# A change to a kernel

A Trainium2 kernel in Tile. Each change is traced through the code before it is run; then its result is given, and at the end why.

## The inputs

From the reference program:

~~~python
D_MODEL = 1024
BATCH = 1
SEQ = 256
DEPTH = 2
DEC_BATCH = 8
DEC_SEQ = 1
PAST_LEN = 1024
PAGE_SIZE = 128
N_A_LAYERS = DEPTH // 2
N_B_LAYERS = DEPTH - N_A_LAYERS
SSM_GROUP = 16
N_SSM_GROUPS = D_MODEL // SSM_GROUP
SSM_STATE = 64
DT_MIN = 1e-3
DT_MAX = 1e-1
DIL_WINDOWS = (128, 512, 2048)
DIL_RATES = (1, 4, 16)
N_DIL = 3
HEADS_PER_GROUP = 8
HEAD_DIM = 64
ATTN_WIDTH = HEADS_PER_GROUP * HEAD_DIM
D_FF = 2816
EPS = 1e-6
NEG = -1e30
kernel_name = 'yoco_s5_dilated_alibi_macaron'
~~~

The reference program's inputs, by name, type and shape:

~~~text
x_prompt: float32 [1, 256, 1024]
x_sample: float32 [8, 1, 1024]
state_ssm_re: float32 [1, 8, 64, 64]
state_ssm_im: float32 [1, 8, 64, 64]
cache_kv_w128: float32 [8, 128, 2, 8, 64]
cache_kv_w512: float32 [8, 512, 2, 8, 64]
cache_kv_w2048: float32 [8, 1024, 2, 8, 64]
norm_ffn1: float32 [2, 1024]
ffn1_w_in: float32 [2, 1024, 5632]
ffn1_w_out: float32 [2, 2816, 1024]
norm_mix: float32 [2, 1024]
norm_ffn2: float32 [2, 1024]
ffn2_w_in: float32 [2, 1024, 5632]
ffn2_w_out: float32 [2, 2816, 1024]
norm_kv: float32 [1024]
norm_final: float32 [1024]
ssm_log_dt: float32 [1, 64]
ssm_lambda_re: float32 [1, 64, 64]
ssm_lambda_im: float32 [1, 64, 64]
ssm_b_re: float32 [1, 64, 64, 16]
ssm_b_im: float32 [1, 64, 64, 16]
ssm_c_re: float32 [1, 64, 16, 64]
ssm_c_im: float32 [1, 64, 16, 64]
ssm_d: float32 [1, 64, 16]
glu_w: float32 [1, 1024, 2048]
glu_b: float32 [1, 2048]
attn_w_q: float32 [1, 1024, 1536]
attn_w_kv: float32 [1024, 3072]
attn_w_o: float32 [1, 512, 1024]
~~~

## The kernel

This version passes the check below. Parts that the changes do not touch are left out, as marked.

~~~python
import math
import numpy as np
import concourse.bass as bass
from concourse import mybir
F32 = mybir.dt.float32
F32R = mybir.dt.float32r
I32 = mybir.dt.int32
AF = mybir.ActivationFunctionType
ALU = mybir.AluOpType
AX = mybir.AxisListType
PSUM = bass.MemoryType.PSUM
P = 128
KC = 8
NPR = 256
NS = 8
N = NPR + NS
HC = 22
GP = 32
EPS = 1e-6
DIL = (1, 4, 16)
NCACHE = (128, 128, 64)
NKEY = (129, 129, 65)
THIRDS = ((0, 8), (8, 15), (15, 22))
KVQ = (('k', 0), ('q', 0), ('k', 1), ('q', 1), ('q', 2), ('k', 2), ('k', 3), ('q', 3), ('v', 0), ('v', 1), ('v', 2), ('v', 3))
PARTS = ((5.5, 'scores', 0, 1), (5.5, 'sample_q', 0), (6, 'scores', 0, 0), (6.5, 'probs', 0, 0), (7.5, 'norms', 0, 0),
         (8, 'probs', 0, 1), (8, 'sample_scores', 0, 1), (8, 'sample_scores', 0, 0), (8.5, 'turn', 0, 0, 0),
         (9, 'turn', 0, 0, 2), (9, 'load_k', 1), (10, 'norms', 0, 1), (10.5, 'turn', 0, 1, 0), (10.5, 'turn', 0, 0, 1),
         (11.5, 'scores', 1, 0), (12, 'probs', 1, 0), (12, 'turn', 0, 1, 2), (12.5, 'norms', 1, 0), (13, 'turn', 0, 1, 1),
         (13.5, 'scores', 1, 1), (13.5, 'probs', 1, 1), (13.5, 'sample_q', 1), (14, 'sample_scores', 1, 0),
         (14, 'sample_scores', 1, 1), (14, 'load_k', 2), (15, 'norms', 1, 1), (15.5, 'turn', 1, 1, 0),
         (15.5, 'turn', 1, 1, 1), (15.5, 'turn', 1, 0, 0), (16.5, 'turn', 1, 0, 2), (17.5, 'turn', 1, 1, 2),
         (18, 'scores', 2, 1), (18.5, 'probs', 2, 1), (18.5, 'sample_q', 2), (19, 'turn', 1, 0, 1), (19.5, 'scores', 2, 0),
         (20, 'sample_scores', 2, 1), (20, 'norms', 2, 1), (20, 'sample_scores', 2, 0), (20.5, 'load_k', 3),
         (21, 'probs', 2, 0), (23, 'norms', 2, 0), (24, 'turn', 2, 0, 0), (24, 'turn', 2, 0, 1), (24, 'sample_q', 3),
         (24.5, 'turn', 2, 0, 2), (24.5, 'scores', 3, 0), (25, 'sample_scores', 3, 1), (25, 'probs', 3, 0),
         (25, 'sample_scores', 3, 0), (25, 'turn', 2, 1, 0), (26, 'turn', 2, 1, 1), (26, 'turn', 2, 1, 2),
         (26, 'scores', 3, 1), (26, 'probs', 3, 1), (26, 'tokens', 0, 0), (26.5, 'tokens', 0, 1), (27, 'norms', 3, 0),
         (27.5, 'tokens', 0, 2), (27.5, 'sample_probs'), (28, 'sample_norms'), (28, 'values', 0), (28.5, 'tokens', 1, 0),
         (28.5, 'turn', 3, 0, 0), (28.5, 'sample_turn', 0), (28.5, 'turn', 3, 0, 2), (29, 'sample_new'),
         (29.5, 'sample_turn', 1), (29.5, 'sample_values', 0), (30, 'tokens', 1, 1), (30, 'load_v', 1, 1),
         (30.5, 'tokens', 1, 2), (31, 'norms', 3, 1), (31.5, 'turn', 3, 1, 0), (31.5, 'high'), (31.5, 'turn', 3, 0, 1),
         (32, 'turn', 3, 1, 1), (32, 'tokens', 2, 0), (32.5, 'values', 1), (33, 'sample_values', 1), (33, 'tokens', 2, 2),
         (33.5, 'tokens', 2, 1), (33.5, 'high'), (34, 'high'), (34.5, 'sample_out', 0, 1, 2), (34.5, 'tokens', 3, 0),
         (35, 'values', 2), (36, 'high'), (36.5, 'tokens', 3, 1), (37, 'turn', 3, 1, 2), (37.5, 'sample_out', 3),
         (37.5, 'tokens', 3, 2), (38, 'values', 3))
WO = 3
POOL_LOWS = (2, 3, 5, 6, 7, 8, 9, 12, 14, 17, 22, 23, 25, 28, 29, 30, 31, 33, 36, 37, 39, 40, 42)
PARAM_STEPS = 12
WARM0 = 12
NBLK = 4 * (2 * HC * KC + HC * KC) + 16 * KC + 12 * KC + 24 * KC + 8 * 4
def weight_plan():
    plan = []
    def ffn(which, layer):
        for a, b in THIRDS:
            for i in range(a, b):
                for c in (i, HC + i):
                    plan.append((which + "_w_in", layer, [(k, c) for k in range(KC)]))
            for o in range(KC):
                plan.append((which + "_w_out", layer, [(k, o) for k in range(a, b)]))
    ffn("ffn1", 0)
    for k in range(0, KC, 2):
        plan.append(("glu_w", 0, [(k + i, c) for i in range(2) for c in (0, 8, 1, 9)]))
    for o in range(2, KC):
        for c in (o, 8 + o):
            plan.append(("glu_w", 0, [(k, c) for k in range(KC)]))
    ffn("ffn2", 0)
    ffn("ffn1", 1)
    for kind, j in KVQ:
        for g in range(3):
            c = 4 * g + j if kind == "q" else 8 * g + (4 if kind == "v" else 0) + j
            plan.append(("attn_w_q" if kind == "q" else "attn_w_kv", 0, [(k, c) for k in range(KC)]))
    for o in range(0, KC, 2):
# ... lines 73 to 75 left out
class Program:
    def __init__(self, tc, I, O):
        self.tc, self.nc, self.I, self.O = tc, tc.nc, I, O
# ... lines 79 to 92 left out
    def name(self, s):
        self.uid += 1
        return f"{s}_{self.uid}"
    def T(self, pool, shape, tag, dt=F32, bufs=1):
        return pool.tile(list(shape), dt, tag=tag, name=self.name(tag), bufs=bufs)
    def bank(self, tag):
        return self.ps.tile([P, 512], F32, tag=tag, bufs=self.psb[tag], name=self.name(tag))
    def ts(self, out, a, s1, op0, s2=None, op1=None, eng=None):
        e = eng or self.nc.vector
        if op1 is None:
            e.tensor_scalar(out=out, in0=a, scalar1=s1, scalar2=None, op0=op0)
        else:
            e.tensor_scalar(out=out, in0=a, scalar1=s1, scalar2=s2, op0=op0, op1=op1)
    def stt(self, out, a, s, b, op0, op1):
        self.nc.vector.scalar_tensor_tensor(out=out, in0=a, scalar=s, in1=b, op0=op0, op1=op1)
    def tt(self, out, a, b, op, eng=None):
        (eng or self.nc.vector).tensor_tensor(out=out, in0=a, in1=b, op=op)
    def mul(self, out, a, b, eng=None):
        self.tt(out, a, b, ALU.mult, eng)
    def add(self, out, a, b, eng=None):
        self.tt(out, a, b, ALU.add, eng)
    def sub(self, out, a, b, eng=None):
        self.tt(out, a, b, ALU.subtract, eng)
    def load(self):
        n = len(self.raws)
        if n == len(self.plan):
            return
        m = len(self.plan[n][2])
        raw = self.T(self.wp, [P, 1024], "wraw", bufs=3)
        src = self.I["w"][self.woff * P * P:(self.woff + m) * P * P]
        self.nc.sync.dma_start(raw[:, :m * P], src.rearrange("(p f) -> p f", p=P))
        self.woff += m
        self.raws.append(raw)
    def high(self):
        n = len(self.conv)
        if n == len(self.plan):
            return
        m = len(self.plan[n][2]) * P
        if self.plan[n][0] == "attn_w_o":
            x = self.T(self.kv, [P, 2, 1024], "vc", F32R, bufs=4)
# ... lines 133 to 139 left out
    def low(self, n=None):
        while self.todo and (n is None or n > 0):
            self.sub(*self.todo.pop(0), eng=self.nc.gpsimd if self.lows in self.pool_lows else None)
            self.load()
            self.lows += 1
            n = None if n is None else n - 1
    def slab(self, name, layer, blocks, ahead=0):
        n = self.used
        assert self.plan[n] == (name, layer, blocks), (self.plan[n], name, layer, blocks)
        self.used += 1
        self.low(n + 1 - self.lows - ahead)
        return self.conv[n]
    def mm3(self, out, blk, act, first, last):
        nc = self.nc
        wh, wl = blk
        ah, al = act
        nc.tensor.matmul(out, wh, ah, start=first, stop=False)
        nc.tensor.matmul(out, wh, al, start=False, stop=False)
        nc.tensor.matmul(out, wl, ah, start=False, stop=last)
    def block(self, name, layer, c, acts, k0=0, tag="mm"):
        w = self.slab(name, layer, [(k0 + k, c) for k in range(len(acts))])
        pt = self.bank(tag)
        for k, a in enumerate(acts):
            self.mm3(pt[:, :N], w[k], a, k == 0, k == len(acts) - 1)
        self.high()
        return pt
    def pair(self, specs, acts, tag="mm", between=None, at=0):
        n = len(acts)
        mm = self.nc.tensor.matmul
        ws = [self.slab(name, layer, [(k0 + k, c) for k in range(n)], i) for i, (name, layer, c, k0) in enumerate(specs)]
        pts = [self.bank(tag)[:, :N] for _ in specs]
        for pt, w in zip(pts, ws):
            for k in range(n - 1):
                mm(pt, w[k][0], acts[k][0], start=(k == 0), stop=False)
                mm(pt, w[k][0], acts[k][1], start=False, stop=False)
        for pt, w in zip(pts, ws):
            for k in range(n - 1):
                mm(pt, w[k][1], acts[k][0], start=False, stop=False)
                if between is not None and pt is pts[at // 8] and k == at % 8:
                    between()
            self.mm3(pt, w[n - 1], acts[n - 1], False, True)
            self.high()
        return pts
    def flush(self):
        for fn in self.due:
            fn()
        self.due = []
    def split(self, pool, tag, src, scale=None, mid=None):
# ... lines 188 to 195 left out
        else:
            nc.scalar.activation(hi, src, AF.Copy, scale=scale)
            self.due.append(lambda: self.stt(lo, src, scale, hi.bitcast(F32), ALU.mult, ALU.subtract))
        return hi, lo
    def square(self, c, tag="sq"):
        nc = self.nc
        if c == 0:
            self.ss = [self.T(self.wk, [P, N], "ss")]
            nc.scalar.activation(self.ss[0], self.h[0], AF.Square)
            return
        sq = self.T(self.wk, [P, N], tag, bufs=1 if tag == "sq" else 2)
        if c == KC - 1:
            self.mul(sq, self.h[c], self.h[c])
            self.ss.append(sq)
        else:
            nc.scalar.activation(sq, self.h[c], AF.Square)
            self.add(self.ss[0], self.ss[0], sq, nc.gpsimd)
    def rsqrt(self, r, v, n, mid=None):
        m = n // 2
        cut = (slice(0, m), slice(m, n))
        a = self.T(self.wk, [P, n], "t1", bufs=2)
        b = self.T(self.wk, [P, n], "t2", bufs=2)
        def both(fn):
            for c in cut:
                fn(r[:, c], v[:, c], a[:, c], b[:, c])
        both(lambda r, v, a, b: self.ts(r.bitcast(I32), v.bitcast(I32), -0.5, ALU.mult, float(0x5F3759DF), ALU.add))
        both(lambda r, v, a, b: self.mul(a, r, r))
        both(lambda r, v, a, b: self.mul(a, a, v))
        both(lambda r, v, a, b: self.stt(b, a, -10.0 / 3.0, a, ALU.add, ALU.mult))
        if mid is not None:
            mid()
        both(lambda r, v, a, b: self.stt(r, b, 5.0, r, ALU.add, ALU.mult))
        both(lambda r, v, a, b: self.mul(a, r, r))
        both(lambda r, v, a, b: self.stt(a, a, -0.5 * 0.375 ** 3, v, ALU.mult, ALU.mult))
        both(lambda r, v, a, b: self.stt(r, a, 1.5 * 0.375, r, ALU.add, ALU.mult))
    def stat(self):
        pt = self.bank("aux")
        n = len(self.ss)
        for i, x in enumerate(self.ss):
            w = self.ones if x.dtype == F32R else self.ones.bitcast(F32)
            self.nc.tensor.matmul(pt[:, :N], w, x, start=(i == 0), stop=(i == n - 1))
        return pt
    def total(self):
        ss, sq = self.ss
        self.stt(ss, ss, KC * EPS, sq, ALU.add, ALU.add)
        self.ss = [ss]
    def parts(self):
        ss, sq = self.ss
        hi = self.T(self.wk, [P, N], "t1", F32R, bufs=2)
        lo = self.T(self.wk, [P, N], "t2", F32R, bufs=2)
        self.stt(hi, ss, KC * EPS, sq, ALU.add, ALU.add)
        self.total()
        self.sub(lo, ss, hi.bitcast(F32))
        self.ss = [hi, lo]
    def norm(self, tag="r", pool=None, pt=None, mid=None):
        if pt is None:
            pt = self.stat()
        r = self.T(pool or self.wk, [P, N], tag)
        self.rsqrt(r, pt[:, :N], N, mid)
        return r
    def hg(self, c, which, tag="hg"):
        g = self.gains[:, which, c:c + 1]
        return self.split(self.act, f"{tag}{c}", self.h[c], g)
# ... lines 259 to 315 left out
    def build(self):
        tc, nc, I = self.tc, self.nc, self.I
        self.psb = {"mm": 4, "aux": 4}
        with (
            tc.tile_pool(name="const", bufs=1) as self.cp,
            tc.tile_pool(name="weights", bufs=1) as self.wp,
            tc.tile_pool(name="acts", bufs=1) as self.act,
            tc.tile_pool(name="work", bufs=1) as self.wk,
            tc.tile_pool(name="ps", bufs=1, space=PSUM) as self.ps,
            tc.manual_schedule(),
        ):
            nc.scalar.preload_act_table(AF.Silu)
            self.gains = self.cp.tile([P, 8, KC], F32, name="gains")
            self.hx = [self.act.tile([P, KC // 2, N], F32, name=f"h{k}") for k in range(2)]
            self.h = [self.hx[c // 4][:, c % 4] for c in range(KC)]
            def load_x(c):
                nc.sync.dma_start(self.hx[c // 4][:, c % 4:c % 4 + 2], I["x"][:, c:c + 2])
            self.ones = self.cp.tile([P, P], F32R, name="ones")
# ... lines 334 to 336 left out
            self.ident = self.cp.tile([P, P], F32, name="ident")
            with tc.tile_pool(name="s5", bufs=1) as self.s5:
                self.prm = self.s5.tile([P, 3, GP], F32, name="prm")
# ... lines 340 to 358 left out
                def square(c):
                    nc.scalar.activation(sq[c], self.h[c], AF.Square)
                def add(a, b):
                    self.add(sq[a], sq[a], sq[b])
# ... lines 363 to 384 left out
                def post(o):
                    self.square(o)
                    if o in (2, 3):
                        self.s5_up(o - 2)
# ... lines 389 to 393 left out
            with tc.tile_pool(name="kvp", bufs=1) as self.kv:
                def post(o):
                    self.square(o)
                    nxt.append(self.hg(o, 3))
                def fill():
                    for _ in range(4):
                        yield
                    for o in range(KC):
                        yield
                        kvt.append(self.split(self.kv, f"hkv{o}", self.h[o], self.gains[:, 4, o:o + 1]))
                        yield
                        self.flush()
                    while True:
                        yield
                        self.fetch(1)
                def norm(**k):
                    self.rkv = self.norm("rkv", self.kv, **k)
                    return self.rkv
                self.ffn("ffn2", 0, hg, post, self.norm)
                hg, nxt2 = nxt, []
                def post(o):
                    self.square(o)
                    nxt2.append(self.hg(o, 5))
# ... lines 417 to 419 left out
            def post(o):
                self.square(o)
                if o == 0:
                    self.ts(self.ss[0], self.ss[0], KC * EPS, ALU.add, eng=nc.gpsimd)
                nc.scalar.activation(self.h[o], self.h[o], AF.Copy, scale=self.gains[:, 7, o:o + 1])
# ... lines 425 to 431 left out
    def s5_load(self):
        nc, I, s5 = self.nc, self.I, self.s5
        self.G = [s5.tile([P, GP, 4, 32], F32, name=f"G{j}") for j in range(2)]
        self.Tm = s5.tile([P, GP, 4, 32], F32, name="Tm")
        self.glub = s5.tile([P, 16], F32, name="glub")
        nc.sync.dma_start(self.glub, I["glub"])
        self.s0 = s5.tile([P, 2, GP, NS], F32, name="s0")
        nc.sync.dma_start(self.s0, I["s0"])
        self.fins = s5.tile([P, 2, GP, NS], F32, name="fins")
        self.inj = [s5.tile([P, GP, P], F32, name=f"inj{j}") for j in range(2)]
        self.rot = [s5.tile([P, GP, 64], F32, name=f"rot{j}") for j in range(2)]
        self.fin = s5.tile([P, 2, GP], F32, name="fin")
        self.ap = [s5.tile([P, GP, 5], F32, name=f"ap{j}") for j in range(2)]
        self.mag4 = s5.tile([P, GP], F32, name="mag4")
        self.ur = [None] * KC
    def fma(self, out, a, s, b, op0, op1, eng):
        self.ts(out, a, s, op0, eng=eng)
        self.tt(out, out, b, op1, eng)
# ... lines 450 to 459 left out
        self.ts(c, c, 1.0, ALU.add, eng=e)
        self.ts(a.bitcast(I32), b, 127.0, ALU.add, 8388608.0, ALU.mult, e)
        self.mul(out, c, a, e)
    def wrap(self, y, x, shift, add, tmp, e):
        C1, C2, C3 = 6.28125, 1.93500518798828125e-3, 3.01991598195675e-7
        k, z = tmp
        self.ts(k, x, 1.0 / (2 * math.pi), ALU.mult, shift, ALU.add, e)
        self.ts(k, k, 12582912.0, ALU.add, eng=e)
        self.ts(k, k, -12582912.0, ALU.add, eng=e)
        self.fma(y, k, -C1, x, ALU.mult, ALU.add, e)
        self.fma(z, k, -C2, y, ALU.mult, ALU.add, e)
        self.fma(y, k, -C3, z, ALU.mult, ALU.add, e)
        if add:
            self.ts(y, y, add, ALU.add, eng=e)
        self.ts(y, y, -3.1415925, ALU.max, 3.1415925, ALU.min, e)
    def cmul(self, o, a, b, t, eng=None):
        self.mul(t[0], a[0], b[0], eng)
        self.mul(t[1], a[1], b[1], eng)
        self.sub(o[0], t[0], t[1], eng)
        self.mul(t[0], a[0], b[1], eng)
        self.mul(t[1], a[1], b[0], eng)
        self.add(o[1], t[0], t[1], eng)
    def s5_build(self):
        nc, I, s5 = self.nc, self.I, self.s5
        pg = nc.gpsimd
        sm = lambda n: s5.tile([P, GP], F32, name=self.name(n))
# ... lines 486 to 525 left out
        self.ccs = s5.tile([P, 2, GP], F32, name="ccs")
# ... lines 527 to 531 left out
        nap = s5.tile([P, GP, 5], F32, name="nap")
        self.ts(nap, ap[1], -1.0, ALU.mult, eng=pg)
        src = {}
        def fetch(c, *names):
            for n in names if c < KC else ():
                src[n] = self.T(s5, {"br": [P, 2, 4, 4, 16], "bc": [P, 4, 4, 16]}[n], n)
                nc.sync.dma_start(src[n], I[n][c])
        self.ts(self.glub, self.glub, 0.5, ALU.mult, eng=pg)
        fetch(0, "br", "bc")
        for _ in range(PARAM_STEPS):
# ... lines 542 to 581 left out
        dd = s5.tile([P, KC, 32], F32, name="dd")
# ... lines 583 to 646 left out
        def spread(c):
            m = matrices(c) if c < KC else iter(())
            g = lags(c - 1) if c else iter(())
            for n in range(5):
                next(m, None)
                next(g, None)
                if n == 4:
                    next(rots, None)
                yield
        for c in range(KC + 1):
            yield from spread(c)
        for _ in rots:
# ... lines 659 to 662 left out
    def s5_up(self, c):
        nc = self.nc
        h, g = self.h[c], self.gains[:, 1, c:c + 1]
        up = self.upk[c % 4]
        e = (lambda out, x: nc.scalar.activation(out, x, AF.Copy, scale=g)) if c > 3 else (
            lambda out, x: self.ts(out, x, g, ALU.mult))
        e(up[:, :, 8:72], h[:, :NPR].rearrange("p (m s) -> p s m", s=4))
        e(up[:, 0, 0:8], h[:, NPR:])
        e(up[:, 3, 72:80], h[:, NPR:])
    def s5_sel(self, c, tag):
        nc, up = self.nc, self.upk[c % 4]
        pt = self.selb[c] = self.bank(tag)
        for j in range(4):
            for s in range(4):
                nc.tensor.matmul(pt[32 * s:32 * s + 32, j * 80:j * 80 + 80], self.ident[:, 32 * j:32 * j + 32],
                                 up[:, s], start=True, stop=True, tile_position=(0, 32 * s))
    def s5_scale(self, c, rr):
        u = self.ur[c] = self.T(self.act, [P, 4, 80], f"hg{c}h")
        self.mul(u, self.selb.pop(c)[:, :320].rearrange("p (a b) -> p a b", b=80),
                 rr[:, None, :].to_broadcast([P, 4, 80]))
    def s5_mixer(self):
# ... lines 684 to 687 left out
        for c in range(2):
            self.s5_sel(c, "mm")
        pt = self.bank("aux")
        for s in range(4):
            for c0, cols in ((8, lambda z: z[:, :NPR].rearrange("p (m s) -> p s m", s=4)[:, s]),
                             (0, lambda z: z[:, NPR:]), (72, lambda z: z[:, NPR:])):
                n = 64 if c0 == 8 else 8
                out = pt[32 * s:32 * s + 32, c0:c0 + n]
                nc.tensor.matmul(out, self.ones.bitcast(F32)[:, 0:32], cols(self.ss[0]), start=True, stop=True,
                                 tile_position=(0, 32 * s))
        for c in range(2, 6):
            self.s5_up(c)
        for c in (2, 3, 4, 5):
            self.s5_sel(c, "mm" if c < 4 else "aux")
        self.s5_up(6)
        self.s5_up(7)
        rr = s5.tile([P, 80], F32, name="rr")
        self.rsqrt(rr, pt[:, :80], 80)
        NB = 2
# ... lines 707 to 712 left out
        def stage_v(c):
            u = self.ur[c]
            st[c] = v = [self.bank("mm" if c in (1, 3) else "aux") for _ in range(2)]
            for o in range(2):
                for j in range(4):
                    nc.tensor.matmul(v[o][:, j * 72:j * 72 + 72], self.inj[o][:, 4 * c + j], u[:, j, 8:80],
                                     start=True, stop=True)
        def stage_m(c):
            v = [z[:, :288].rearrange("p (a b) -> p a b", b=72) for z in st.pop(c)]
            gs = slice(4 * c, 4 * c + 4)
            C, S = rot[0][:, gs], rot[1][:, gs]
            tmp = [self.T(wk, [P, 4, 64], tag, bufs=1 + (tag[0] == "t")) for tag in ("t1", "t2", "t1", ("r", "ss")[c % 2])]
            self.mul(tmp[0], v[0][:, :, 0:64], C)
            self.mul(tmp[3], v[0][:, :, 0:64], S)
            self.mul(tmp[2], v[1][:, :, 0:64], C)
            self.mul(tmp[1], v[1][:, :, 0:64], S)
            e = pg if c else nc.vector
            self.add(tmp[0], tmp[0], tmp[1], e)
            self.sub(tmp[2], tmp[2], tmp[3], e)
# ... lines 732 to 735 left out
        def stage_x(c):
            tmp = st.pop(c)
            z = self.T(s5, [P, 2, 4, 64], "A")
            for o in range(2):
                nc.vector.tensor_tensor_scan(
                    out=z[:, o].rearrange("p a b -> p (a b)"), data0=dec.rearrange("p a b -> p (a b)"),
                    data1=tmp[2 * o].rearrange("p a b -> p (a b)"), initial=0.0, op0=ALU.mult, op1=ALU.add)
            gs = slice(4 * c, 4 * c + 4)
            C, S = rot[0][:, gs], rot[1][:, gs]
            if c < 2:
# ... lines 746 to 751 left out
            for o in range(2):
                nc.scalar.copy(x[o][:, :, 0:8], self.s0[:, o, gs])
            self.mul(xr, z[:, 0], C)
            self.mul(xi, z[:, 0], S, pg)
# ... lines 756 to 762 left out
        def stage_y(c):
            x, u = st.pop(c), self.ur[c]
            yp = self.bank("aux")
            for s in range(4):
                c0 = 0 if s == 0 else 8
                for k in range(3):
                    for j in range(4):
# ... lines 770 to 772 left out
                        else:
                            w, a = self.G[k - 1][:, g, s], x[k - 1][:, j, c0:72]
                        nc.tensor.matmul(yp[32 * j:32 * j + 32, s * 72 + c0:s * 72 + 72], w, a,
                                         start=(k == 0), stop=(k == 2), tile_position=(0, 32 * j))
            y = self.T(wk, [P, N], "sq")
# ... lines 778 to 781 left out
        def stage_g(c, i):
            if i == 0:
                if c == 0:
                    glu.extend(self.bank("mm") for _ in range(2 * NB))
                if c % 2 == 0:
                    self.gw = self.slab("glu_w", 0, cols(c))
            w = self.gw[4 * (c % 2):4 * (c % 2) + 4]
            self.mm3(glu[i][:, :N], w[i], acc[c], c == 0, c == KC - 1)
            if i == 2 * NB - 1 and c % 2:
                self.high()
        def gate(o, pv, pz):
            t1 = self.T(wk, [P, N], "t1", bufs=2)
            t2 = self.T(wk, [P, N], "t2", bufs=2)
            nc.scalar.activation(t2, pz[:, :N], AF.Tanh, bias=self.glub[:, 8 + o:9 + o], scale=0.5)
            nc.scalar.activation(t1, pv[:, :N], AF.Identity, bias=self.glub[:, o:o + 1], scale=0.5)
            return t1, t2
        def out(o, t1, t2):
            self.stt(t1, t2, 1.0, t1, ALU.add, ALU.mult)
            self.add(self.h[o], self.h[o], t1)
            self.square(o)
            hg.append(self.hg(o, 2))
            if o < KC - 1:
                self.low()
            self.flush()
# ... lines 806 to 843 left out
                    stage_g(0, i)
        nc.sync.dma_start(self.O["sp"], self.fin)
        nc.sync.dma_start(self.O["ss"], self.fins)
        specs = lambda o: [("glu_w", 0, o), ("glu_w", 0, 8 + o)]
        w7 = self.gw
        w = self.slab("glu_w", 0, [(k, 2) for k in range(KC)])
        p2 = [self.bank("aux")]
        for k in range(KC - 1):
            self.mm3(p2[0][:, :N], w[k], acc[k], k == 0, False)
        for i in range(2 * NB):
            self.mm3(glu[i][:, :N], w7[4 + i], acc[7], False, True)
        t0 = gate(0, glu[0], glu[1])
        self.high()
        self.mm3(p2[0][:, :N], w[7], acc[7], False, True)
        t1 = gate(1, glu[2], glu[3])
        self.high()
        out(0, *t0)
        p2.append(self.block(*specs(2)[1], acc, tag="aux"))
        out(1, *t1)
        out(2, *gate(2, *p2))
        for o in range(3, KC):
            ps = [self.block(*s, acc) for s in specs(o)]
            self.low(1)
            out(o, *gate(o, *ps))
        return hg
    def attn_load(self):
        nc, I, kv = self.nc, self.I, self.kv
        self.bias = kv.tile([P, 1152], F32, name="bias")
        nc.sync.dma_start(self.bias, I["bias"])
        self.sbias = kv.tile([P, 323], F32, name="sbias")
        nc.sync.dma_start(self.sbias, I["sbias"])
        self.dmask = kv.tile([P, 8, 64], F32, name="dmask")
        nc.sync.dma_start(self.dmask, I["dmask"])
        self.sel = kv.tile([P, 4], F32, name="sel")
        nc.sync.dma_start(self.sel, I["sel"])
        self.SS = [kv.tile([P, 323], F32, name=f"SS{q}") for q in range(2)]
        self.vs = kv.tile([P, 4, 3, NS], F32, name="vs")
        self.pn = kv.tile([P, 4, 3, NS], F32, name="pn")
        self.pr = kv.tile([P, 2, 3, 4], F32, name="pr")
        self.kc = {}
        self.vc = {}
        self.loads = []
        self.load_k(0)
        self.v2 = None
        for q in range(2):
            for i in range(3):
                if q == 0 or i != 1:
                    self.load_v(q, i)
    def fetch(self, n):
        for _ in range(min(n, len(self.loads))):
            self.loads.pop(0)()
    def load_k(self, j):
        def load(q, g):
            t = self.T(self.kv, [P, 4, NKEY[g]], f"kc{g}", bufs=2)
            self.nc.sync.dma_start(t, self.I[f"kc{g}"][j, q])
            self.kc[j, q, g] = t
        for q in range(2):
            for g in range(3):
                self.loads.append(lambda q=q, g=g: load(q, g))
    def load_v(self, q, i):
        def load(b):
            if b == 0:
                if i < 2 or q == 0:
                    v = self.T(self.kv, [P, 4, 512], "vc", bufs=4)
                    if i == 2:
                        self.v2 = v
                self.vc[q, i] = self.v2[64 * q:64 * q + 64] if i == 2 else v
            self.nc.sync.dma_start(self.vc[q, i][:, b:b + 2], self.I[f"vc{i}"][:, 4 * q + b:4 * q + b + 2])
        for b in (0, 2):
            self.loads.append(lambda b=b: load(b))
    def kvq(self, kind, g, j, acts, t, mid):
        nc, kv = self.nc, self.kv
        if kind == "q":
            pt = self.block("attn_w_q", 0, 4 * g + j, acts)
            x = self.T(self.act, [P, N], f"hid{4 + g}{'hl'[j % 2]}")
            self.stt(x, pt[:, :N], 0.125, self.rq, ALU.mult, ALU.mult)
            t[kind, g] = x
            mid()
# ... lines 922 to 935 left out
        self.low()
    def tokens(self, j, g, t):
        nc = self.nc
        x = t["v", g]
        vt = self.T(self.kv, [P, 2, P], f"vt{g}", bufs=2)
        z = self.bank("aux")
        for k in range(2):
            nc.tensor.transpose(z[:, k * P:(k + 1) * P], x[:, k * P:(k + 1) * P], self.ident)
        nc.scalar.copy(vt, z[:, :256].rearrange("p (a b) -> p a b", b=P))
        t["vt", g] = vt
    def sample_q(self, j, t):
        nc, kv = self.nc, self.kv
        qb = t["qb"] = self.T(kv, [P, 3, NS, 32], "qb")
        nc.gpsimd.memset(qb, 0.0)
        for g in range(3):
            for k in range(2):
                ps_ = slice(64 * k, 64 * k + 64)
                nc.gpsimd.tensor_copy(qb[ps_, g, :, 2 * j + k], t["q", g][ps_, NPR:])
            for q in range(2):
                nc.gpsimd.tensor_copy(self.kc[j, q, g][:, :, 128 if g == 0 else 0],
                                      t["k", g][:, NPR + 4 * q:NPR + 4 * q + 4])
    def sample_scores(self, j, q, t):
        nc = self.nc
        pt = self.bank("aux")
        for g, c0 in enumerate((0, 194, 129)):
            kc = self.kc.pop((j, q, g))
            for b in range(4):
                nc.tensor.matmul(pt[32 * b:32 * b + 32, c0:c0 + NKEY[g]], t["qb"][:, g, 4 * q + b], kc[:, b],
                                 start=True, stop=True, tile_position=(0, 32 * b))
        self.add(self.SS[q], self.sbias if j == 0 else self.SS[q], pt[:, :323])
    def exps(self, *ss):
        nc, kv = self.nc, self.kv
        ms = [self.T(kv, [P, 1], "m", bufs=4) for _ in ss]
        ls = [self.T(kv, [P, 1], "l", bufs=4) for _ in ss]
        for s, m, l in zip(ss, ms, ls):
            nc.vector.tensor_reduce(out=m, in_=s, axis=AX.X, op=ALU.max, negate=True)
            nc.scalar.activation(s, s, AF.Exp, bias=m, accum_out=l)
        return ls
    def scale(self, ss, ls):
        for s, l in zip(ss, ls):
            self.nc.vector.reciprocal(l, l)
            self.nc.scalar.activation(s, s, AF.Copy, scale=l)
    def scores(self, j, k, t):
        nc, kv = self.nc, self.kv
        ps_ = slice(64 * k, 64 * k + 64)
        sl = 2.0 ** (-(2 * j + k) / 3.0)
        b0, b1, b2 = (self.bank("aux") for _ in range(3))
        dst = ((b0, 0), (b0, 256), (b1, 0))
        for g in range(3):
            kt, qt = t["k", g], t["q", g]
            z, o = dst[g]
            nc.tensor.matmul(z[:, o:o + 256], qt[ps_, 128:256], kt[ps_, 0:256], start=True, stop=True)
            nc.tensor.matmul(b2[:, g * P:(g + 1) * P], qt[ps_, 0:128], kt[ps_, 0:128], start=True, stop=True)
        s1 = self.T(kv, [P, 768], "S1", bufs=2)
        s0 = self.T(kv, [P, 384], "S0", bufs=2)
        self.stt(s1[:, 0:512], self.bias[:, 0:512], sl, b0[:, :512], ALU.mult, ALU.add)
        self.stt(s1[:, 512:768], self.bias[:, 512:768], sl, b1[:, :256], ALU.mult, ALU.add)
        self.stt(s0, self.bias[:, 768:1152], sl, b2[:, :384], ALU.mult, ALU.add)
        t["p", k] = s1, s0
    def probs(self, j, k, t):
        t["l", k] = self.exps(*t["p", k])
    def norms(self, j, k, t):
        self.scale(t["p", k], t["l", k])
    def turn(self, j, k, g, t):
        nc = self.nc
        s1, s0 = t["p", k]
        if j == 2:
            if k == 0:
                t["b", g] = self.T(self.act, [P, 2, P], f"hg{6 + g // 2}{'hl'[g % 2]}")
            pt = self.T(self.act, [P, 2 * P], f"hg{2 * k + g // 2}{'hl'[g % 2]}"), t["b", g][:, k]
        else:
            if g == 0:
                t["pt", k] = self.T(self.kv, [P, 3, 384], "PT", bufs=4)
            pt = t["pt", k][:, g, 0:256], t["pt", k][:, g, 256:384]
        z = self.bank("aux")
        nc.tensor.transpose(z[:, 0:128], s0[:, g * P:(g + 1) * P], self.ident)
        for kk in range(2):
            nc.tensor.transpose(z[:, 128 + kk * P:256 + kk * P],
                                s1[:, g * 256 + kk * P:g * 256 + (kk + 1) * P], self.ident)
        copy = nc.vector.tensor_copy if g == 1 else nc.scalar.copy
        if j == 2:
            for x, c in zip(pt, (slice(0, 256), slice(256, 384))):
                copy(x, z[:, c])
        else:
            copy(t["pt", k][:, g], z[:, :384])
        t["pt", k, g] = pt
    def values(self, j, t):
        nc = self.nc
        z = self.bank("aux")
        for g in range(3):
            for kk in range(2):
                for k in range(2):
                    nc.tensor.matmul(z[64 * k:64 * k + 64, kk * P:256], t["vt", g][:, kk, 64 * k:64 * k + 64],
                                     t["pt", k, g][kk],
                                     start=(g == 0 and kk == 0), stop=(g == 2 and kk == 1),
                                     tile_position=(0, 64 * k))
        hi, lo = self.mg[j]
        nc.scalar.copy(hi[:, :NPR], z[:, :NPR])
        self.sub(lo[:, :NPR], z[:, :NPR], hi.bitcast(F32)[:, :NPR])
    TILES = ((0, 128), (195, 128), (130, 64))
    NEW = (128, 194, 129)
    def sample_probs(self):
        self.sl = self.exps(*self.SS)
    def sample_norms(self):
        self.scale(self.SS, self.sl)
    def sample_turn(self, q):
        nc = self.nc
        z = self.bank("aux")
        ps_ = slice(64 * q, 64 * q + 64)
        for i, (c0, n) in enumerate(self.TILES):
            if i == 2:
                c0, n = c0 - 64 * q, n + 64 * q
            nc.tensor.transpose(z[:n, i * P:(i + 1) * P], self.SS[q][:, c0:c0 + n], self.ident)
        pT = self.T(self.kv, [P, 384], "spT", bufs=2)
        nc.scalar.copy(pT[:, 0:256], z[:, 0:256])
        nc.scalar.copy(pT[ps_, 256:384], z[ps_, 256:384])
        self.spT[q] = pT
    def sample_new(self):
        nc = self.nc
        for q in range(2):
            for g, c in enumerate(self.NEW):
                self.ts(self.pr[:, q, g], self.sel, self.SS[q][:, c:c + 1], ALU.mult)
        z = self.bank("aux")
        zv = z[:, :96].rearrange("p (j q x) -> p j q x", j=4, q=2)
        for j in range(4):
            nc.tensor.matmul(z[:, 24 * j:24 * j + 24], self.dmask[:, 2 * j:2 * j + 2].rearrange("p a b -> p (a b)"),
                             self.pr.rearrange("p q g b -> p (q g b)"), start=True, stop=True)
        for q in range(2):
            nc.scalar.copy(self.pn[:, :, :, 4 * q:4 * q + 4], zv[:, :, q].rearrange("p j (g b) -> p j g b", g=3))
    def sample_values(self, q):
        nc, kv = self.nc, self.kv
        o = self.bank("aux")
        for i, (c0, n) in enumerate(self.TILES):
            r0 = 64 * q if i == 2 else 0
            for b in range(4):
                nc.tensor.matmul(o[32 * b:32 * b + 32, :],
                                 self.spT[q][r0:r0 + n, i * P + 32 * b:i * P + 32 * b + 32], self.vc[q, i][:, b],
                                 start=(i == 0), stop=(i == 2), tile_position=(r0, 32 * b))
        om = self.om[q] = self.T(kv, [P, 4, NKEY[0]], "kc0", bufs=2).rearrange(
            "p a b -> p (a b)")[:, :512].rearrange("p (a b) -> p a b", b=64)
        self.mul(om, o.rearrange("p (a b) -> p a b", b=64), self.dmask)
    def sample_out(self, *js):
        nc, kv = self.nc, self.kv
        if js[0] == 0:
            z = self.bank("aux")
            zv = z[:, :32].rearrange("p (j b) -> p j b", b=NS)
            for q in range(2):
                for j in range(4):
                    nc.tensor.matmul(zv[:, j, 4 * q:4 * q + 4],
                                     self.om[q][:, 2 * j:2 * j + 2].rearrange("p a b -> p (a b)"),
                                     self.sel, start=True, stop=True)
            self.mo = self.T(kv, [P, 4, NS], "mo")
            nc.scalar.copy(self.mo, zv)
        a = slice(js[0], js[-1] + 1)
        self.mul(self.pn[:, a], self.pn[:, a], self.vs[:, a])
        for g in range(3):
# ... lines 1092 to 1096 left out
    def attention(self, hq, hkv):
# ... lines 1098 to 1102 left out
        t = [{} for _ in range(4)]
        parts = list(PARTS)
        def due(n):
            while parts and parts[0][0] <= n:
                part, *a = parts.pop(0)[1:]
                if part in ("scores", "probs", "norms", "turn", "tokens", "values", "sample_q", "sample_scores"):
                    a.append(t[a[0]])
                getattr(self, part)(*a)
# ... lines 1111 to 1121 left out
        for o in range(WO):
            if o % 2 == 0:
                w = self.slab("attn_w_o", 0, [(k, o + i) for i in range(2) for k in range(4)])
                ws += [w[0:4], w[4:8]]
            pts.append(self.bank("mm" if o < 4 else "aux"))
            for k in range(3):
                self.mm3(pts[o][:, :N], ws[o][k], self.mg[k], k == 0, False)
            due(37 + o)
        for o in range(KC):
            if o < WO:
                pt = pts[o]
                self.mm3(pt[:, :N], ws[o][3], self.mg[3], False, True)
            else:
                if o % 2 == 0:
                    w = self.slab("attn_w_o", 0, [(k, o + i) for i in range(2) for k in range(4)])
                pt = self.bank("mm")
                for k in range(4):
                    self.mm3(pt[:, :N], w[4 * (o % 2) + k], self.mg[k], k == 0, k == 3)
            self.add(self.h[o], self.h[o], pt[:, :N])
            self.flush()
            hg.append(self.hg(o, 6))
            self.square(o, ("sq", "t1", "t2")[o % 3])
            if o == KC - 1:
                self.flush()
            self.low()
        return hg
def _tables():
    neg = -1e30
    i = np.arange(256)
    bias = np.zeros((P, 1152), np.float64)
    full = np.zeros((3, 256, 256))
    for g in range(3):
        slope = 2.0 ** (-8.0 * (8 * g + 1) / 24.0)
        diff = i[:, None] - i[None, :]
        ok = (diff >= 0) & (diff % DIL[g] == 0) & (diff <= (128, 512, 2048)[g])
        full[g] = np.where(ok, -slope * diff, neg)
        bias[:, g * 256:(g + 1) * 256] = full[g][128:]
        bias[:, 768 + g * 128:768 + (g + 1) * 128] = full[g][:128, :128]
    sb = np.zeros((4, 32, 323))
    for h in range(8):
        sl = [2.0 ** (-8.0 * (8 * g + h + 1) / 24.0) for g in range(3)]
        sb[:, h, 0:128] = -sl[0] * (128 - np.arange(128))
        sb[:, h, 130:194] = -sl[2] * 16 * (64 - np.arange(64))
        sb[:, h, 195:323] = -sl[1] * 4 * (128 - np.arange(128))
    dm = np.zeros((4, 32, 8))
    dm[:, np.arange(8), np.arange(8)] = 1.0
    sel = np.zeros((4, 32, 4))
    for b in range(4):
        sel[b, :, b] = 1.0
    f = lambda a: np.ascontiguousarray(a.astype(np.float32))
    return {"bias": f(bias), "sbias": f(sb.reshape(P, 323)), "dmask": f(np.repeat(dm.reshape(P, 8, 1), 64, 2)),
            "sel": f(sel.reshape(P, 4)), "ident": np.eye(P, dtype=np.float32)}
def _pair(a):
    a = a.reshape((GP, 2, 64) + a.shape[2:])
    a = np.moveaxis(a, 0, 2)
    return a.reshape((P, GP) + a.shape[3:])
def _arrays(v):
    A = dict(_tables())
    x = np.concatenate([v["x_prompt"][0], v["x_sample"][:, 0]], 0)
    A["x"] = x.T.reshape(KC, P, N).transpose(1, 0, 2)
    g = [v["norm_ffn1"][0], v["norm_mix"][0], v["norm_ffn2"][0], v["norm_ffn1"][1], v["norm_kv"],
         v["norm_mix"][1], v["norm_ffn2"][1], v["norm_final"]]
    A["gains"] = np.stack(g).reshape(8, KC, P).transpose(2, 0, 1)
    ldt = np.broadcast_to(v["ssm_log_dt"][0][:, None], (64, 64))
    A["ssm"] = np.stack([_pair(v["ssm_lambda_re"][0]), _pair(v["ssm_lambda_im"][0]), _pair(ldt)], 1)
    A["glub"] = v["glu_b"][0].reshape(16, P).T
    A["s0"] = np.stack([_pair(v[f"state_ssm_{z}"][0].transpose(1, 2, 0)) for z in ("re", "im")], 1)
    bc = [_pair(v["ssm_b_re"][0]), _pair(v["ssm_b_im"][0]),
          _pair(v["ssm_c_re"][0].transpose(0, 2, 1)), _pair(v["ssm_c_im"][0].transpose(0, 2, 1))]
    A["bc"] = np.stack(bc, 1).reshape(P, 4, KC, 4, 16).transpose(2, 0, 1, 3, 4)
    br = np.stack(bc[:2], 0).reshape(2, 4, 32, KC, 4, 16).transpose(3, 2, 0, 1, 4, 5)
    A["br"] = np.tile(br, (1, 4, 1, 1, 1, 1))
    dd = np.zeros((4, 32, KC, 32), np.float32)
    d = v["ssm_d"][0].reshape(KC, 4, 32)
    dd[:, np.arange(32), :, np.arange(32)] = d.transpose(2, 1, 0)
    A["dd"] = dd.reshape(P, KC, 32)
    caches = [v["cache_kv_w128"], v["cache_kv_w512"][:, ::4], v["cache_kv_w2048"][:, ::16]]
    for n, c in enumerate(caches):
        n_k = c.shape[1]
        k = c[:, :, 0].reshape(2, 4, n_k, 4, P)
        kc = np.zeros((4, 2, P, 4, n_k + 1), np.float32)
        o = 0 if n == 0 else 1
        kc[..., o:o + n_k] = k.transpose(3, 0, 4, 1, 2)
# ... lines 1205 to 1207 left out
_OUT = {"y": (P, KC, N), "kv": (24, P, N), "sp": (P, 2, GP), "ss": (P, 2, GP, NS)}
def kernel(**inputs):
# ... lines 1210 to 1215 left out
    I = {k: nc.dram_tensor(f"in_{k}", a.shape, mybir.dt.from_np(a.dtype), kind="ExternalInput").ap()
         for k, a in arrays.items()}
    I["w"] = nc.dram_tensor("in_w", (NBLK * P * P,), F32, kind="ExternalInput").ap()
    O = {k: nc.dram_tensor(f"out_{k}", s, F32, kind="ExternalOutput").ap() for k, s in _OUT.items()}
# ... lines 1220 to 1225 left out
    for name, layer, blocks in prog.plan:
        m = v[name] if name == "attn_w_kv" else v[name][layer]
        n = len(blocks)
        dst = w[off:off + n * P * P].reshape(P, n, P)
        for i, (k, c) in enumerate(blocks):
            dst[:, i] = m[k * P:(k + 1) * P, c * P:(c + 1) * P]
        off += n * P * P
    arrays["w"] = w
    r = run_bass_kernel_spmd(nc, [{f"in_{k}": a for k, a in arrays.items()}], core_ids=[0]).results[0]
    y = r["out_y"].transpose(2, 1, 0).reshape(N, KC * P)
    kv = r["out_kv"].reshape(3, 2, 4 * P, N).transpose(0, 3, 1, 2).reshape(3, N, 2, 8, 64)
    def unpair(a):
        a = a.reshape((2, 64, GP) + a.shape[2:])
        return np.moveaxis(a, 2, 0).reshape((64, 64) + a.shape[3:])
    sp = [unpair(r["out_sp"][:, k])[None, None] for k in range(2)]
    ss = [unpair(r["out_ss"][:, k]).transpose(2, 0, 1)[None] for k in range(2)]
    c = np.ascontiguousarray
    return (c(y[None, :NPR]), c(y[NPR:, None]), c(sp[0]), c(sp[1]),
            c(kv[0][None, 128:NPR]), c(kv[1][None, :NPR]), c(kv[2][None, :NPR]),
            c(ss[0]), c(ss[1]),
            c(kv[0][NPR:, None]), c(kv[1][NPR:, None]), c(kv[2][NPR:, None]))
~~~

## The check

Each version is built for the chip and then run in the instruction-level simulator with its race detector on. The run must end, and the outputs must be finite and agree with the reference within bounds. A version can fail by a data race, a semaphore race, a deadlock, NaN or inf, wrong values, a read of memory that it has not written, or a refusal by the build. The simulator fills memory that was never written with NaN and refuses most reads of bytes that still belong to an earlier tile. Tile gives a tile its slot at its first write; tiles of one tag take their slots in the order in which the code first writes them, while other ready work may be reordered; a deadlock over slots is found when the kernel is built.

## Change 1, to the kernel above

~~~diff
--- before.py
+++ after.py
@@ -22,27 +22,30 @@
 NKEY = (129, 129, 65)
 THIRDS = ((0, 8), (8, 15), (15, 22))
 KVQ = (('k', 0), ('q', 0), ('k', 1), ('q', 1), ('q', 2), ('k', 2), ('k', 3), ('q', 3), ('v', 0), ('v', 1), ('v', 2), ('v', 3))
-PARTS = ((5.5, 'scores', 0, 1), (5.5, 'sample_q', 0), (6, 'scores', 0, 0), (6.5, 'probs', 0, 0), (7.5, 'norms', 0, 0),
-         (8, 'probs', 0, 1), (8, 'sample_scores', 0, 1), (8, 'sample_scores', 0, 0), (8.5, 'turn', 0, 0, 0),
-         (9, 'turn', 0, 0, 2), (9, 'load_k', 1), (10, 'norms', 0, 1), (10.5, 'turn', 0, 1, 0), (10.5, 'turn', 0, 0, 1),
-         (11.5, 'scores', 1, 0), (12, 'probs', 1, 0), (12, 'turn', 0, 1, 2), (12.5, 'norms', 1, 0), (13, 'turn', 0, 1, 1),
-         (13.5, 'scores', 1, 1), (13.5, 'probs', 1, 1), (13.5, 'sample_q', 1), (14, 'sample_scores', 1, 0),
-         (14, 'sample_scores', 1, 1), (14, 'load_k', 2), (15, 'norms', 1, 1), (15.5, 'turn', 1, 1, 0),
-         (15.5, 'turn', 1, 1, 1), (15.5, 'turn', 1, 0, 0), (16.5, 'turn', 1, 0, 2), (17.5, 'turn', 1, 1, 2),
-         (18, 'scores', 2, 1), (18.5, 'probs', 2, 1), (18.5, 'sample_q', 2), (19, 'turn', 1, 0, 1), (19.5, 'scores', 2, 0),
-         (20, 'sample_scores', 2, 1), (20, 'norms', 2, 1), (20, 'sample_scores', 2, 0), (20.5, 'load_k', 3),
-         (21, 'probs', 2, 0), (23, 'norms', 2, 0), (24, 'turn', 2, 0, 0), (24, 'turn', 2, 0, 1), (24, 'sample_q', 3),
-         (24.5, 'turn', 2, 0, 2), (24.5, 'scores', 3, 0), (25, 'sample_scores', 3, 1), (25, 'probs', 3, 0),
-         (25, 'sample_scores', 3, 0), (25, 'turn', 2, 1, 0), (26, 'turn', 2, 1, 1), (26, 'turn', 2, 1, 2),
-         (26, 'scores', 3, 1), (26, 'probs', 3, 1), (26, 'tokens', 0, 0), (26.5, 'tokens', 0, 1), (27, 'norms', 3, 0),
-         (27.5, 'tokens', 0, 2), (27.5, 'sample_probs'), (28, 'sample_norms'), (28, 'values', 0), (28.5, 'tokens', 1, 0),
-         (28.5, 'turn', 3, 0, 0), (28.5, 'sample_turn', 0), (28.5, 'turn', 3, 0, 2), (29, 'sample_new'),
+PARTS = ((5.5, 'sample_q', 0), (5.5, 'scores', 0, 0), (6, 'scores', 0, 1), (6.5, 'scores', 0, 2),
+         (7, 'probs', 0, 0), (7.5, 'probs', 0, 1), (8, 'norms', 0, 0), (8, 'sample_scores', 0, 1),
+         (8, 'sample_scores', 0, 0), (8.5, 'turn', 0, 0, 0), (9, 'turn', 0, 0, 2), (9, 'load_k', 1),
+         (9, 'norms', 0, 1), (9.5, 'turn', 0, 0, 1), (10, 'turn', 0, 1, 0), (10.5, 'turn', 0, 1, 1),
+         (11, 'turn', 0, 1, 2), (11.5, 'scores', 1, 0), (12, 'scores', 1, 1), (12.5, 'scores', 1, 2),
+         (13, 'probs', 1, 0), (13.5, 'probs', 1, 1), (13.5, 'sample_q', 1), (14, 'sample_scores', 1, 0),
+         (14, 'sample_scores', 1, 1), (14, 'load_k', 2), (14, 'norms', 1, 0), (14.5, 'turn', 1, 0, 0),
+         (15, 'turn', 1, 0, 2), (15, 'norms', 1, 1), (15.5, 'turn', 1, 0, 1), (16, 'turn', 1, 1, 0),
+         (16.5, 'turn', 1, 1, 1), (17, 'turn', 1, 1, 2), (17.5, 'scores', 2, 0), (18, 'scores', 2, 1),
+         (18.5, 'scores', 2, 2), (18.5, 'sample_q', 2), (19, 'probs', 2, 0), (19.5, 'probs', 2, 1),
+         (20, 'sample_scores', 2, 1), (20, 'norms', 2, 0), (20, 'sample_scores', 2, 0), (20.5, 'load_k', 3),
+         (21, 'norms', 2, 1), (24, 'turn', 2, 0, 0), (24, 'sample_q', 3), (24.5, 'turn', 2, 0, 1),
+         (24.5, 'turn', 2, 0, 2), (25, 'sample_scores', 3, 1), (25, 'sample_scores', 3, 0), (25, 'turn', 2, 1, 0),
+         (25.5, 'turn', 2, 1, 1), (25.5, 'turn', 2, 1, 2), (26, 'scores', 3, 0), (26, 'tokens', 0, 0),
+         (26.5, 'scores', 3, 1), (26.5, 'tokens', 0, 1), (27, 'scores', 3, 2), (27, 'probs', 3, 0),
+         (27.5, 'tokens', 0, 2), (27.5, 'probs', 3, 1), (27.5, 'sample_probs'), (28, 'norms', 3, 0),
+         (28, 'sample_norms'), (28, 'values', 0), (28.5, 'tokens', 1, 0), (28.5, 'turn', 3, 0, 0),
+         (28.5, 'sample_turn', 0), (28.5, 'norms', 3, 1), (28.5, 'turn', 3, 0, 2), (29, 'sample_new'),
          (29.5, 'sample_turn', 1), (29.5, 'sample_values', 0), (30, 'tokens', 1, 1), (30, 'load_v', 1, 1),
-         (30.5, 'tokens', 1, 2), (31, 'norms', 3, 1), (31.5, 'turn', 3, 1, 0), (31.5, 'high'), (31.5, 'turn', 3, 0, 1),
-         (32, 'turn', 3, 1, 1), (32, 'tokens', 2, 0), (32.5, 'values', 1), (33, 'sample_values', 1), (33, 'tokens', 2, 2),
-         (33.5, 'tokens', 2, 1), (33.5, 'high'), (34, 'high'), (34.5, 'sample_out', 0, 1, 2), (34.5, 'tokens', 3, 0),
-         (35, 'values', 2), (36, 'high'), (36.5, 'tokens', 3, 1), (37, 'turn', 3, 1, 2), (37.5, 'sample_out', 3),
-         (37.5, 'tokens', 3, 2), (38, 'values', 3))
+         (30.5, 'tokens', 1, 2), (31, 'turn', 3, 0, 1), (31.5, 'turn', 3, 1, 0), (31.5, 'high'),
+         (32, 'turn', 3, 1, 1), (32, 'tokens', 2, 0), (32.5, 'values', 1), (33, 'sample_values', 1),
+         (33, 'tokens', 2, 2), (33.5, 'tokens', 2, 1), (33.5, 'high'), (34, 'high'), (34.5, 'sample_out', 0, 1, 2),
+         (34.5, 'tokens', 3, 0), (35, 'turn', 3, 1, 2), (35, 'values', 2), (36, 'high'), (36.5, 'tokens', 3, 1),
+         (37.5, 'sample_out', 3), (37.5, 'tokens', 3, 2), (38, 'values', 3))
 WO = 3
 POOL_LOWS = (2, 3, 5, 6, 7, 8, 9, 12, 14, 17, 22, 23, 25, 28, 29, 30, 31, 33, 36, 37, 39, 40, 42)
 PARAM_STEPS = 12
@@ -868,7 +871,7 @@
         return hg
     def attn_load(self):
         nc, I, kv = self.nc, self.I, self.kv
-        self.bias = kv.tile([P, 1152], F32, name="bias")
+        self.bias = kv.tile([P, 3, 384], F32, name="bias")
         nc.sync.dma_start(self.bias, I["bias"])
         self.sbias = kv.tile([P, 323], F32, name="sbias")
         nc.sync.dma_start(self.sbias, I["sbias"])
@@ -965,34 +968,32 @@
         self.add(self.SS[q], self.sbias if j == 0 else self.SS[q], pt[:, :323])
     def exps(self, *ss):
         nc, kv = self.nc, self.kv
-        ms = [self.T(kv, [P, 1], "m", bufs=4) for _ in ss]
-        ls = [self.T(kv, [P, 1], "l", bufs=4) for _ in ss]
+        ms = [self.T(kv, [P, 1], "m", bufs=6) for _ in ss]
+        ls = [self.T(kv, [P, 1], "l", bufs=6) for _ in ss]
         for s, m, l in zip(ss, ms, ls):
-            nc.vector.tensor_reduce(out=m, in_=s, axis=AX.X, op=ALU.max, negate=True)
+            nc.vector.tensor_reduce(out=m, in_=s, axis=AX.XY if len(s.shape) == 3 else AX.X, op=ALU.max, negate=True)
             nc.scalar.activation(s, s, AF.Exp, bias=m, accum_out=l)
         return ls
     def scale(self, ss, ls):
         for s, l in zip(ss, ls):
             self.nc.vector.reciprocal(l, l)
             self.nc.scalar.activation(s, s, AF.Copy, scale=l)
-    def scores(self, j, k, t):
+    def scores(self, j, g, t):
         nc, kv = self.nc, self.kv
-        ps_ = slice(64 * k, 64 * k + 64)
-        sl = 2.0 ** (-(2 * j + k) / 3.0)
-        b0, b1, b2 = (self.bank("aux") for _ in range(3))
-        dst = ((b0, 0), (b0, 256), (b1, 0))
-        for g in range(3):
-            kt, qt = t["k", g], t["q", g]
-            z, o = dst[g]
-            nc.tensor.matmul(z[:, o:o + 256], qt[ps_, 128:256], kt[ps_, 0:256], start=True, stop=True)
-            nc.tensor.matmul(b2[:, g * P:(g + 1) * P], qt[ps_, 0:128], kt[ps_, 0:128], start=True, stop=True)
-        s1 = self.T(kv, [P, 768], "S1", bufs=2)
-        s0 = self.T(kv, [P, 384], "S0", bufs=2)
-        self.stt(s1[:, 0:512], self.bias[:, 0:512], sl, b0[:, :512], ALU.mult, ALU.add)
-        self.stt(s1[:, 512:768], self.bias[:, 512:768], sl, b1[:, :256], ALU.mult, ALU.add)
-        self.stt(s0, self.bias[:, 768:1152], sl, b2[:, :384], ALU.mult, ALU.add)
-        t["p", k] = s1, s0
+        if g == 0:
+            t["p"] = [self.T(kv, [P, 3, 384], "S", bufs=2) for _ in range(2)]
+        kt, qt = t["k", g], t["q", g]
+        zs = [self.bank("aux") for _ in range(2)]
+        for c, q, n in ((0, slice(128, 256), 256), (256, slice(0, 128), 128)):
+            for k, z in enumerate(zs):
+                ps_ = slice(64 * k, 64 * k + 64)
+                nc.tensor.matmul(z[:, c:c + n], qt[ps_, q], kt[ps_, 0:n], start=True, stop=True)
+        for k, z in enumerate(zs):
+            sl = 2.0 ** (-(2 * j + k) / 3.0)
+            self.stt(t["p"][k][:, g], self.bias[:, g], sl, z[:, :384], ALU.mult, ALU.add)
     def probs(self, j, k, t):
+        s = t["p"][k]
+        t["p", k] = s[:, :, 0:256], s[:, :, 256:384]
         t["l", k] = self.exps(*t["p", k])
     def norms(self, j, k, t):
         self.scale(t["p", k], t["l", k])
@@ -1008,10 +1009,9 @@
                 t["pt", k] = self.T(self.kv, [P, 3, 384], "PT", bufs=4)
             pt = t["pt", k][:, g, 0:256], t["pt", k][:, g, 256:384]
         z = self.bank("aux")
-        nc.tensor.transpose(z[:, 0:128], s0[:, g * P:(g + 1) * P], self.ident)
+        nc.tensor.transpose(z[:, 0:128], s0[:, g], self.ident)
         for kk in range(2):
-            nc.tensor.transpose(z[:, 128 + kk * P:256 + kk * P],
-                                s1[:, g * 256 + kk * P:g * 256 + (kk + 1) * P], self.ident)
+            nc.tensor.transpose(z[:, 128 + kk * P:256 + kk * P], s1[:, g, kk * P:(kk + 1) * P], self.ident)
         copy = nc.vector.tensor_copy if g == 1 else nc.scalar.copy
         if j == 2:
             for x, c in zip(pt, (slice(0, 256), slice(256, 384))):
@@ -1148,15 +1148,15 @@
 def _tables():
     neg = -1e30
     i = np.arange(256)
-    bias = np.zeros((P, 1152), np.float64)
+    bias = np.zeros((P, 3, 384), np.float64)
     full = np.zeros((3, 256, 256))
     for g in range(3):
         slope = 2.0 ** (-8.0 * (8 * g + 1) / 24.0)
         diff = i[:, None] - i[None, :]
         ok = (diff >= 0) & (diff % DIL[g] == 0) & (diff <= (128, 512, 2048)[g])
         full[g] = np.where(ok, -slope * diff, neg)
-        bias[:, g * 256:(g + 1) * 256] = full[g][128:]
-        bias[:, 768 + g * 128:768 + (g + 1) * 128] = full[g][:128, :128]
+        bias[:, g, :256] = full[g][128:]
+        bias[:, g, 256:] = full[g][:128, :128]
     sb = np.zeros((4, 32, 323))
     for h in range(8):
         sl = [2.0 ** (-8.0 * (8 * g + h + 1) / 24.0) for g in range(3)]
~~~

### Trace

**Step 1. The hunks.**
- `PARTS`: new times; `scores` goes from (j, head k) to (j, group g), twelve calls instead of eight. Touches the order of tags `S`, `PT`, `m`, `l`, `aux`.
- `attn_load`: `bias` becomes [P, 3, 384], still 1152 floats.
- `exps`: `m` and `l` go to six buffers; the reduce takes `AX.XY` for 3-D views.
- `scores`: tag `S` ([P, 3, 384], 2 buffers) replaces `S1` and `S0`; two `aux` banks per call replace three.
- `probs`: makes the views `t["p", k]`.
- `turn`: transposes index [:, g, ...].
- `_tables`: bias is filled per group.

**Step 2. Order of PARTS.** `due` pops only while `parts[0][0] <= n`, so an out-of-order entry would delay those behind it. The times run 5.5, 5.5, 6, 6.5, 7, 7.5, 8, ... 13.5, 14, ... 17, 17.5, ... 21, 24, 24.5, ... 28.5, 29, ... 38, never falling. Twelve `scores`, eight `probs`, eight `norms` and 24 `turn` entries are present. For j = 3 the turns are (0,0), (0,2), (0,1), (1,0), (1,1), (1,2), the last at 35, before `values` 3 at 38.

**Step 3. Are q and k there when `scores` asks?** The calls of `due` inside the projection loop are left out. By `KVQ`, three blocks per entry, k0 is blocks 0–2, q0 3–5, k1 6–8, q1 9–11, q2 12–14, k2 15–17, k3 18–20, q3 21–23.
- The first `scores` calls are at 5.5 and 11.5, the times at which the old code already read all groups of q0,k0 (5.5) and q1,k1 (11.5).
- For j = 2 the old first call was at 18 and the new one is at 17.5. It reads only `t["k", 0]`, block 15, and `t["q", 0]`, block 12. Group 2, block 17, is read at 18.5. This holds whichever side of `mid` the k tile is entered on.
- j = 3 starts at 26, after block 23.

**Step 4. Are q and k still alive?** Some reads are later: (0,2) at 6.5 against 6, (3,2) at 27 against 26. A q tile uses `hid{4 + g}{'hl'[j % 2]}`, so q0's tile is replaced from block 12 and q1's from 21; their reads end at 6.5 and 13.5. The k tag is left out. With per-group reuse, group 2 of k1 is block 8, after 6.5; for j = 3, group 0 is read at 26 and group 2 at 27, before v1's groups at 27 and 29. No conflict is visible in the printed lines.

**Step 5. Slots of `S`.** Two tiles are taken at g = 0, so both of the previous j must be finished.
- j = 0: last turn at 11, next tiles at 11.5.
- j = 1: last turn at 17, next at 17.5.
- j = 2: last turns at 25.5, next at 26.

Every reader is issued before the write that needs its slot, so no cycle arises. Bytes: 2 × 4608 = 9216, exactly the old 2 × 3072 + 2 × 1536. The growth is four [P, 1] tiles, so the space sum is skipped.

**Step 6. `m` and `l`.** Does the tail exhaust them? `probs` 3,0 at 27, `probs` 3,1 at 27.5 and `sample_probs` at 27.5 come before `norms` 3,0 at 28. Each makes two `l` tiles, so six are live, and the buffers are `bufs=6`. With the old four this would have blocked; the changed line closes it. The j = 2 tiles were last read at 20 and 21. At j = 0, four are live at 7.5.

**Step 7. `PT`, `vt`, caches.** `PT` is taken by j = 0 and j = 1, four slots. The fifth is at 28.5 for j = 3, and `values` 0 at 28 precedes it. `tokens` 2 at 32 needs the `vt` slot of `values` 0, done at 28; `tokens` 3 at 34.5 follows `values` 1 at 32.5. `sample_q`, `sample_scores`, `load_k`, `load_v` and `high` keep their times and mutual order, so `kc` and `vc` reuse is unchanged. For j = 2, `turn` k = 0 makes `t["b", g]` at 24 and 24.5 before k = 1 uses it at 25 and 25.5; the `hg` slots are taken from 24, as before, after q3's last block.

**Step 8. PSUM in `scores`.** The two heads contract over partitions 0–63 and 64–127, hence two row tiles interleaved on TensorE. Could they meet in one bank? The Trainium skill's PSUM page says that writes from different row tiles into one bank collide. Here `for k, z in enumerate(zs)` gives each head its own bank: head 0 writes columns 0–255 and 256–383 of `zs[0]`, head 1 those of `zs[1]`. Both matmuls in a bank are single-step groups with `start=True`. The second clears the bank's bits, not its data, and nothing accumulates there, so columns 0–255 survive. The output is 384 of 512 floats, and `z[:, :384]` reads only written columns. Two of four `aux` banks are held, and the `stt` calls that follow release them.

**Step 9. Operands and values.** `stt` has one PSUM input, `z`, and one SBUF input, `self.bias[:, g]`, both [P, 384]. Bias columns 0–255 hold `full[g][128:]`, matching queries 128–255 against 256 keys; columns 256–383 hold the first square, matching the second matmul. The slope factor is unchanged.

`probs` splits [:, :, 0:256] and [:, :, 256:384] after all three groups are written: group 2 at 6.5, 12.5, 18.5, 27, against 7, 13, 19, 27 (listed later). The key `"p"` is distinct from `("p", k)`.

Does `AX.XY` leave three maxima? Reducing both free dimensions of [P, 3, 256] gives [P, 1], matching `m`. The exponent's `accum_out` sums along all free elements, 768 or 384, as the joint softmax needs. `self.SS` is 2-D and keeps `AX.X`.

**Step 10. `norms` before `turn`.** Pairs: 8 / 8.5, 9 / 10, 14 / 14.5, 15 / 16, 20 / 24, 21 / 24, 28 / 28.5, 28.5 / 31.5. In `turn`, `s0[:, g]` and `s1[:, g, kk * P:(kk + 1) * P]` give the same 128-column squares as the old flat slices.

**Step 11. Weighing.** No fault was found. The riskiest access is the interleaved pair of row tiles in `scores`, closed by the separate bank per head; next are the six live `l` tiles, closed by `bufs=6`. What remains open is the left-out k/v tags and the builder's handling of a 3-D reduce and accumulate. The forecast is that the version passes.

Verdict before the run: it passes the check (chance of passing: 88 in 100).

### Result

The version passed the check. It also gave the right result on a Trainium2 chip.

## Why change 1 passed

A near version deadlocked:

~~~text
DeadlockException: Deadlock detected!
Tile l_1832_11355 (needed by I-11358, InstActivation from kernel.py::975) is waiting for a slot of tag 'l' of pool 'kvp' (bufs=4); all of that tag's slots are held by l_1818_11302, l_1819_11303, l_1828_11347, l_1829_11348.
If the tiles on a line above must be live at the same time, raise bufs= for their tag or give some of them another tag.
  line 1220, in kernel: with tile.TileContext(nc) as tc:
~~~

From that version to this one:

~~~diff
--- before.py
+++ after.py
@@ -969,6 +969,6 @@
     def exps(self, *ss):
         nc, kv = self.nc, self.kv
-        ms = [self.T(kv, [P, 1], "m", bufs=4) for _ in ss]
-        ls = [self.T(kv, [P, 1], "l", bufs=4) for _ in ss]
+        ms = [self.T(kv, [P, 1], "m", bufs=6) for _ in ss]
+        ls = [self.T(kv, [P, 1], "l", bufs=6) for _ in ss]
         for s, m, l in zip(ss, ms, ls):
             nc.vector.tensor_reduce(out=m, in_=s, axis=AX.XY if len(s.shape) == 3 else AX.X, op=ALU.max, negate=True)
~~~

The tightest place is the stretch at 27 to 28 in `PARTS`: `(27, 'probs', 3, 0)`, `(27.5, 'probs', 3, 1)` and `(27.5, 'sample_probs')` all come before `(28, 'norms', 3, 0)`.

Each calls `exps` with two tensors, and each tensor takes one `l` tile as `accum_out`. An `l` tile stays live until `scale` uses it, and for head 0 that is `norms` 3,0. So 2 + 2 + 2 = 6 `l` tiles are live at once, and `"l", bufs=6` holds exactly that.

The near version had `bufs=4`. Its message says that `l_1832_11355`, needed by an InstActivation, waits for tag 'l' while l_1818, l_1819, l_1828 and l_1829 hold all slots. The holders are likely the pairs of `probs` 3,0 and 3,1, and the waiter the first of `sample_probs`. The numbers fit: after l_1829, `sample_probs` names two `m` tiles (1830, 1831) and then `l` 1832.

The slots come free only through `norms`, listed after the waiting activation, and under this kernel's `tc.manual_schedule()` ScalarE issues its instructions in the order written, so the wait closes a cycle. The rule comes from the message: tiles live together need as many slots. Tile finds this while building, so the near version gives no program.

The `m` tiles are read by the same `exps` activation; whether six are needed there is not run.

The trace in hindsight. Step 6 decided it: six live `l` tiles against `bufs=6`, with the remark that four would have blocked, which is what the near version's message shows.

One number is false. Step 10 lists the pair "21 / 24": the first turn of j = 2, head 1 is `(25, 'turn', 2, 1, 0)`, so the pair is 21 / 25. The order still holds.

The result settles step 4's open doubt on the left-out k and v tags, and step 11's on the builder's 3-D reduce and accumulate. Step 3 also rested on left-out lines for when `due` runs. The chip run gave the right result; it times no separate step.

To carry over. When a change to a schedule list moves the consumers of small per-call tiles later, count the tiles of each tag made before the first release listed after them, and compare that with `bufs`.
